# A change to a kernel

A Trainium2 kernel in Tile. Each change is traced through the code before it is run; then its result is given, and at the end why.

## The inputs

From the reference program:

~~~python
D_MODEL = 1024
BATCH = 1
SEQ = 512
DEPTH = 2
DEC_BATCH = 8
DEC_SEQ = 8
PAST_LEN = 1024
PAGE_SIZE = 128
N_EVEN = (DEPTH + 1) // 2
N_ODD = DEPTH // 2
A_WIDTH = D_MODEL // 2
CHUNK = 128
A_GROUPS = 4
A_GROUP_DIM = A_WIDTH // A_GROUPS
B_HEADS = 4
B_QK_DIM = 64
B_V_DIM = 2 * B_QK_DIM
B_WIDTH = B_HEADS * B_V_DIM
IN_EVEN_WIDTH = 2 * A_WIDTH + 2 * B_HEADS * 2 * B_QK_DIM + B_WIDTH
Q_BLOCK = 128
SCALE = B_QK_DIM ** -0.5
SSM_GROUP = 16
SSM_GROUPS = D_MODEL // SSM_GROUP
SSM_STATE = 64
D_FF = ((8 * D_MODEL // 3 + 255) // 256) * 256
EPS = 1e-6
kernel_name = 'hybrid_sgu_diffattn_s5_step'
_first_inputs = setup_inputs
_narrow_inputs = setup_inputs
~~~

The reference program's inputs, by name, type and shape:

~~~text
x_prompt: float32 [1, 512, 1024]
x_sample: float32 [8, 8, 1024]
cache_k: float32 [1, 80, 128, 4, 128]
cache_v: float32 [1, 80, 128, 4, 128]
page_table: int32 [8, 8]
state_ssm_re: float32 [1, 8, 64, 64]
state_ssm_im: float32 [1, 8, 64, 64]
norm_mix: float32 [2, 1024]
norm_ffn: float32 [2, 1024]
norm_final: float32 [1024]
w_in_even: float32 [1, 1024, 2560]
w_out_even: float32 [1, 1024, 1024]
sgu_norm: float32 [1, 512]
sgu_w: float32 [1, 4, 128, 128]
sgu_b: float32 [1, 4, 128]
lambda_q1: float32 [1, 64]
lambda_k1: float32 [1, 64]
lambda_q2: float32 [1, 64]
lambda_k2: float32 [1, 64]
attn_subln: float32 [1, 128]
ssm_a_re: float32 [1, 64, 64]
ssm_a_im: float32 [1, 64, 64]
ssm_log_dt: float32 [1, 64]
ssm_b_re: float32 [1, 64, 64, 16]
ssm_b_im: float32 [1, 64, 64, 16]
ssm_c_re: float32 [1, 64, 16, 64]
ssm_c_im: float32 [1, 64, 16, 64]
ssm_d: float32 [1, 1024]
w_glu: float32 [1, 1024, 2048]
b_glu: float32 [1, 2048]
w_ffn_in: float32 [2, 1024, 5632]
w_ffn_out: float32 [2, 2816, 1024]
~~~

## The kernel

This version passes the check below. Parts that the changes do not touch are left out, as marked.

~~~python
import math
from contextlib import ExitStack
import concourse.bass as bass
import concourse.tile as tile
from concourse import mybir
from concourse._compat import with_exitstack
from concourse.masks import make_identity
F32 = mybir.dt.float32
F32R = mybir.dt.float32r
I32 = mybir.dt.int32
AF = mybir.ActivationFunctionType
ALU = mybir.AluOpType
AX = mybir.AxisListType
P = 128
NT = 576
NP = 512
HF = 288
DM = 1024
KD = 8
FF = 2816
NF = 22
EPS = 1e-6
NB = 8
NCH = 72
NR, NA, NPG, NWR = 42, 19, 6, 2
FPARTS = ((0, 6), (6, 6), (12, 6), (18, 4))
class Driver:
    def __init__(self):
        self.sides = []
    def add(self, gen, pace):
        s = [gen, pace, 0.0]
        self.sides.append(s)
        return s
    def tick(self, amount=1.0):
        for s in list(self.sides):
            s[2] += s[1] * amount
            while s[2] >= 1.0 and s in self.sides:
                s[2] -= 1.0
                self.step(s)
    def step(self, s):
        try:
            next(s[0])
        except StopIteration:
            self.sides.remove(s)
    def drain(self, *which):
        todo = [s for s in self.sides if not which or s in which]
        while any(s in self.sides for s in todo):
            for s in todo:
                if s in self.sides:
                    self.step(s)
@with_exitstack
def kernel_body(ctx, tc, I, O, stop=None, dbg=None):
    nc = tc.nc
    V, A, G, PE, SP = nc.vector, nc.scalar, nc.gpsimd, nc.tensor, nc.sync
    cp = ctx.enter_context(tc.tile_pool(name="cp", bufs=1))
    wr = ctx.enter_context(tc.tile_pool(name="wr", bufs=NWR))
    wh = ctx.enter_context(tc.tile_pool(name="wh", bufs=2))
    ring = ctx.enter_context(tc.tile_pool(name="ring", bufs=NR))
    ap = ctx.enter_context(tc.tile_pool(name="ap", bufs=NA))
    pg = ctx.enter_context(tc.tile_pool(name="pg", bufs=NPG))
    sm = ctx.enter_context(tc.tile_pool(name="sm", bufs=6))
    rp = ctx.enter_context(tc.tile_pool(name="rp", bufs=1))
    pm = ctx.enter_context(tc.tile_pool(name="pm", bufs=3, space=bass.MemoryType.PSUM))
    ps = ctx.enter_context(tc.tile_pool(name="ps", bufs=5, space=bass.MemoryType.PSUM))
    dp = ctx.enter_context(tc.tile_pool(name="dp", bufs=1, space=bass.MemoryType.DRAM))
    cnt = [0]
    def nm(s):
        cnt[0] += 1
        return f"{s}_{cnt[0]}"
    def blk(name, shape=(P, NT), dt=F32):
        return ring.tile(list(shape), dt, tag="ring", name=nm(name))
    def ablk(name, shape=(P, NT), dt=F32):
        return ap.tile(list(shape), dt, tag="ap", name=nm(name))
    def small(name, n, dt=F32):
        return sm.tile([P, n], dt, tag=f"sm{n}", name=nm(name))
    def bank(name, shape=(P, 512)):
        return ps.tile(list(shape), F32, tag="bank", name=nm(name))
    def mbank(name):
        return pm.tile([P, 512], F32, tag="mm", name=nm(name))
    def const(name, shape, dt=F32):
        return cp.tile(list(shape), dt, tag=name, name=name)
    def half(t, hf):
        return t[:, HF * hf:HF * hf + HF]
    def h2(t):
        return t.rearrange("p (h c) -> p h c", h=2)
    def f32(t):
        return t.bitcast(F32)
    drv = Driver()
    ident = const("ident", [P, P])
    make_identity(nc, ident)
# ... lines 91 to 98 left out
    NV = r0
# ... lines 100 to 106 left out
    for hf in range(2):
        for i in range(5):
            n = P if i < 4 else 64
            src = I["x_prompt"][0, P * i:P * i + P] if i < 4 else I["x_sample"].rearrange("b t d -> (b t) d")
            xt[i][hf] = blk("xt", (P, 512))
            SP.dma_start(out=xt[i][hf][0:n], in_=src[:, 512 * hf:512 * hf + 512])
    def rsqrt(v, n, parts=P):
        ii = small("rsi", n, I32)[0:parts]
        V.tensor_scalar(ii, v.bitcast(I32), 1, None, op0=ALU.logical_shift_right)
# ... lines 116 to 125 left out
    def rstd_from(ssq, n, dim, parts=P):
        v = small("var", n)[0:parts]
        V.tensor_scalar(v, ssq, 1.0 / dim, EPS, op0=ALU.mult, op1=ALU.add)
        return rsqrt(v, n, parts)
    def bcast_rows(rstd):
        pb = [bank("rbp"), bank("rbq")]
        rb = rp.tile([P, NT], F32, tag="rb", name=nm("rb"))
        for i in range(5):
# ... lines 134 to 136 left out
            c = P * (i % 4)
            PE.matmul(pb[i // 4][:, c:c + n], lhsT=ones[0:n, :], rhs=dg[0:n, 0:n], start=True, stop=True)
            if i == 1:
                A.copy(rb[:, 0:256], pb[0][:, 0:256])
        A.copy(rb[:, 256:512], pb[0][:, 256:512])
        A.copy(rb[:, 512:NT], pb[1][:, 0:64])
        return rb
    def split(src, scale=None):
        hi = blk("hi", dt=F32R)
        lo = blk("lo", dt=F32R)
        if scale is None:
            A.copy(hi, src)
            V.tensor_tensor(lo, src, f32(hi), op=ALU.subtract)
        else:
            A.activation(hi, src, AF.Copy, scale=scale)
            V.scalar_tensor_tensor(lo, src, scale, f32(hi), op0=ALU.mult, op1=ALU.subtract)
        return hi, lo
    units = []
    def unit(pairs, nk, body, key=None):
        units.append(dict(w=pairs, nk=nk, body=body))
    def raw_load(u):
        t = wr.tile([P, 8, 256], F32, tag="raw", name=nm("raw"))
        o = 0
        for ap, k0, c0, n in u["load"]:
            nk = u["lnk"]
            SP.dma_start(out=t[:, 0:nk, o:o + n],
                         in_=ap[P * k0:P * (k0 + nk), c0:c0 + n].rearrange("(k p) c -> p k c", p=P))
            o += n
        u["raw"] = t
        return t
    def wsplit(raw, nk, o, lo_eng=None):
        hi = wh.tile([P, 8, P], F32R, tag="wh", name=nm("wh"))
        lo = wh.tile([P, 8, P], F32R, tag="wl", name=nm("wl"))
        src = raw[:, 0:nk, o:o + P]
        A.copy(hi[:, 0:nk], src)
        (lo_eng or V).tensor_tensor(lo[:, 0:nk], src, f32(hi[:, 0:nk]), op=ALU.subtract)
        return hi, lo
    def unit_mm(hl, xs, nk, evac, kmajor):
        hi, lo = hl
        pts = {}
        def mm(k, hf):
            if k == 0:
                pts[hf] = mbank("acc")
            xh, xl = xs[k]
            for wi, (w, x) in enumerate(((hi, xh), (hi, xl), (lo, xh))):
                PE.matmul(pts[hf][:, 0:HF], lhsT=w[:, k, :], rhs=half(x, hf),
                          start=(k == 0 and wi == 0), stop=(k == nk - 1 and wi == 2))
# ... lines 184 to 187 left out
                if k % 2 == 1:
                    yield
            for hf in range(2):
                evac(hf, pts[hf][:, 0:HF])
        else:
            for hf in range(2):
                for k in range(nk):
                    mm(k, hf)
                    if k == nk // 2:
                        yield
                yield
                evac(hf, pts[hf][:, 0:HF])
    class Stream:
        def __init__(self):
            self.q = []
            self.nl = 0
            self.nsp = 0
            self.done = 0
        def push(self, parts, nk, xs, evac, kmajor=False):
            ld = dict(load=parts, lnk=nk)
            for j in range(2):
                self.q.append(dict(ld=ld, j=j, nk=nk, xs=xs, evac=evac[j], km=kmajor and j == 0))
        def prefetch(self):
            while self.nl < len(self.q) and self.nl < self.done + 2 * NWR:
                u = self.q[self.nl]
                if u["j"] == 0:
                    raw_load(u["ld"])
                self.nl += 1
            while self.nsp < len(self.q) and self.nsp < self.done + 2:
                u = self.q[self.nsp]
                u["hl"] = wsplit(u["ld"]["raw"], u["nk"], P * u["j"], G if self.nsp < 2 else None)
                self.nsp += 1
        def run(self, upto):
            while self.done < upto:
                self.prefetch()
                u = self.q[self.done]
                for _ in unit_mm(u["hl"], u["xs"], u["nk"], u["evac"], u["km"]):
                    drv.tick()
                self.done += 1
    W = Stream()
    w_in = I["w_in_even"][0]
    gx = [None] * KD
    qT = [None] * 4
    kT = [None] * 4
    vbT = [None] * 4
    vT = [None] * 4
    uT = [None] * 4
    def ev_scaled(dst, i):
        def f(hf, pt):
            if hf == 0:
                dst[i] = blk("proj")
            V.tensor_tensor(half(dst[i], hf), pt, half(st0.need(), hf), op=ALU.mult)
        return f
    def push_in(dst, c0, j):
        W.push([(w_in, 0, c0 + 256 * j, 256)], KD, gx, [ev_scaled(dst, 2 * j), ev_scaled(dst, 2 * j + 1)],
               kmajor=(dst is qT and j == 0))
    for j in range(2):
        push_in(qT, 1024, j)
        push_in(kT, 1536, j)
        push_in(vbT, 2048, j)
    for dst, c0 in ((vT, 512), (uT, 0)):
        for j in range(2):
            push_in(dst, c0, j)
    W.prefetch()
    dX = [dp.tile([P, NT], F32, name=f"dX{k}") for k in range(KD)]
    ssq0 = small("ssq0", 10)
    V.memset(ssq0, 0.0)
    for hf in range(2):
        for i in range(5):
            n = P if i < 4 else 64
            junk = blk("junk", (P, 512))
            A.activation(junk[0:n], xt[i][hf][0:n], AF.Square, accum_out=ssq0[0:n, 2 * i + hf:2 * i + hf + 1])
    for k in range(KD):
        hf, c = k // 4, (k % 4) * P
        pa, pb = (bank("xT"), bank("xU")) if k % 2 == 0 else (mbank("xT"), bank("xU"))
        for i in range(4):
            PE.transpose(pa[:, P * i:P * i + P], xt[i][hf][:, c:c + P], ident)
        PE.transpose(pb[:, 0:64], xt[4][hf][0:64, c:c + P], ident[0:64, 0:64])
        hi = blk("gxh", dt=F32R)
        lo = blk("gxl", dt=F32R)
        x0 = blk("x")
        gk = g_mix0[:, k:k + 1]
        for pt, cs in ((pa, slice(0, NP)), (pb[:, 0:64], slice(NP, NT))):
            A.activation(hi[:, cs], pt, AF.Copy, scale=gk)
            V.scalar_tensor_tensor(lo[:, cs], pt, gk, f32(hi[:, cs]), op0=ALU.mult, op1=ALU.subtract)
            V.tensor_copy(x0[:, cs], pt)
        A.dma_start(out=dX[k], in_=x0)
        gx[k] = (hi, lo)
    class Stat0:
        rb = None
        def steps(self):
            yield
            s5 = small("s5", 5)
            V.tensor_reduce(s5, ssq0.rearrange("p (i h) -> p i h", h=2), axis=AX.X, op=ALU.add)
            r = rstd_from(s5, 5, DM)
            yield
            yield
            self.rb = bcast_rows(r)
        def start(self):
            self.gen = drv.add(self.steps(), 1.0)
        def need(self):
            if self.rb is None:
                drv.drain(self.gen)
            return self.rb
    st0 = Stat0()
    st0.start()
    def rows_out(srcT, h, po, smp):
        tp = bank("rows")
        for i in range(4):
            PE.transpose(tp[:, P * i:P * i + P], srcT[h][:, P * i:P * i + P], ident)
        tq = bank("rowt")
        PE.transpose(tq[0:64, 0:P], srcT[h][:, NP:NT], ident)
        t = blk("rows", (P, 4, P))
        A.copy(t, tp.rearrange("p (i d) -> p i d", i=4))
        V.tensor_copy(smp[:, h, :], tq[0:64, 0:P])
        SP.dma_start(out=po[0, 0].rearrange("(i p) h d -> h p i d", p=P)[h], in_=t)
        return t
    Vh = [None] * 4
    kn = ablk("kn", (P, 4, 64))
    Vs = ablk("Vs", (64, 4, P))
    ks = ablk("ks", (64, 4, P))
    def krows(h):
        V.tensor_copy(kn[:, h, :], kT[h][:, NP:NT])
        rows_out(kT, h, O[2], ks)
        if h == 3:
            SP.dma_start(out=O[4][0].rearrange("b t h d -> (b t) h d"), in_=ks)
    def vrows(h):
        Vh[h] = rows_out(vbT, h, O[3], Vs)
        if h == 3:
            SP.dma_start(out=O[5][0].rearrange("b t h d -> (b t) h d"), in_=Vs)
    sgn_b = blk("sgn_b", (P, 512))
    A.dma_start(out=sgn_b, in_=I["sgu_norm"][0:1].partition_broadcast(P).rearrange("p o d -> p (o d)"))
    sb_b = blk("sb_b", (P, 4, P))
    A.dma_start(out=sb_b, in_=I["sgu_b"][0:1].partition_broadcast(P).rearrange("p o g t -> p (o g) t"))
    sub_b = const("sub_b", [P, P])
    A.dma_start(out=sub_b, in_=I["attn_subln"][0:1].partition_broadcast(P).rearrange("p o d -> p (o d)"))
    lamt = blk("lamt", (P, 256))
    for n, key in enumerate(("lambda_q1", "lambda_k1", "lambda_q2", "lambda_k2")):
        A.dma_start(out=lamt[:, 64 * n:64 * n + 64], in_=I[key][0:1].partition_broadcast(P).rearrange("p o d -> p (o d)"))
    sgw = blk("sgw", (P, 4, P))
    A.dma_start(out=sgw, in_=I["sgu_w"][0].rearrange("g t s -> t g s"))
    ptt = blk("ptt", (P, 64, 2), I32)
    A.dma_start(out=ptt, in_=I["page_table"].rearrange("a b -> (a b)").bitcast(I32)
                .rearrange("(n two) -> n two", two=2).partition_broadcast(P))
    LAM0 = 0.8 - 0.6 * math.exp(-0.3 * 0)
    lamp = small("lamp", P)
    V.tensor_tensor(lamp.rearrange("p (a c) -> p a c", a=2), lamt.rearrange("p (a b c) -> p a b c", a=2, b=2)[:, :, 0, :],
                    lamt.rearrange("p (a b c) -> p a b c", a=2, b=2)[:, :, 1, :], op=ALU.mult)
    lams = const("lams", [P, 4])
    V.tensor_reduce(lams[:, 0:2], lamp.rearrange("p (a c) -> p a c", a=2), axis=AX.X, op=ALU.add)
    A.activation(lams[:, 0:2], lams[:, 0:2], AF.Exp)
    V.scalar_tensor_tensor(lams[:, 2:3], lams[:, 0:1], LAM0, lams[:, 1:2], op0=ALU.add, op1=ALU.subtract)
    V.tensor_scalar(lams[:, 3:4], lams[:, 2:3], -1.0, None, op0=ALU.mult)
    neglam = lams[:, 3:4]
    V.tensor_scalar(sub_b, sub_b, 1.0 - LAM0, None, op0=ALU.mult)
    cmask = const("cmask", [P, P])
    G.memset(cmask, 0.0)
    G.affine_select(out=cmask, in_=cmask, compare_op=ALU.is_ge, fill=-1e30, base=0, pattern=[[-1, P]], channel_multiplier=1)
    wps = bank("wps")
    for g in range(4):
        PE.transpose(wps[:, P * g:P * g + P], sgw[:, g, :], ident)
    WT = blk("WT", (P, 4, P))
    A.copy(WT, wps.rearrange("p (g t) -> p g t", g=4))
    G.affine_select(out=WT, in_=WT, compare_op=ALU.is_ge, fill=0.0, base=0, pattern=[[0, 4], [1, P]], channel_multiplier=-1)
    ri = const("ri", [P, 8], I32)
    G.iota(ri[:, 0:1], pattern=[[0, 1]], base=0, channel_multiplier=1)
    V.tensor_scalar(ri[:, 1:2], ri[:, 0:1], 7, None, op0=ALU.bitwise_and)
    V.tensor_scalar(ri[:, 2:3], ri[:, 0:1], 4, 1, op0=ALU.logical_shift_right, op1=ALU.bitwise_and)
    V.tensor_scalar(ri[:, 3:4], ri[:, 0:1], 3, 1, op0=ALU.logical_shift_right, op1=ALU.bitwise_and)
    V.tensor_scalar(ri[:, 4:5], ri[:, 0:1], 5, None, op0=ALU.logical_shift_right)
    rf = const("rf", [P, 8])
    V.tensor_copy(rf[:, 0:5], ri[:, 0:5])
    V.scalar_tensor_tensor(rf[:, 5:6], rf[:, 2:3], 8.0, rf[:, 1:2], op0=ALU.mult, op1=ALU.add)
    V.scalar_tensor_tensor(rf[:, 5:6], rf[:, 4:5], 16.0, rf[:, 5:6], op0=ALU.mult, op1=ALU.add)
    V.tensor_scalar(rf[:, 6:7], neglam, 1.0, None, op0=ALU.subtract)
    V.tensor_tensor(rf[:, 6:7], rf[:, 6:7], rf[:, 3:4], op=ALU.mult)
    V.tensor_scalar(rf[:, 6:7], rf[:, 6:7], 1.0, None, op0=ALU.add)
    sgn = rf[:, 6:7]
    coli = blk("coli", (P, P), I32)
    G.iota(coli, pattern=[[1, P]], base=0, channel_multiplier=0)
    colf = blk("colf", (P, P))
    V.tensor_copy(colf, coli)
    csel = const("csel", [P, 64])
    V.tensor_scalar(csel, colf[:, 0:64], rf[:, 5:6], None, op0=ALU.is_equal)
    maskw = const("maskw", [P, 14, 8])
    mtmp = small("mtmp", P, I32)
# ... lines 374 to 401 left out
    bps = bank("bps")
    PE.matmul(bps[0:64, 0:256], lhsT=r8.rearrange("p a b -> p (a b)"), rhs=w8.rearrange("p g a b -> p (g a b)"), start=True, stop=True)
    BD = blk("BD", (64, 4, 64))
    V.tensor_tensor(BD, bps[0:64, 0:256].rearrange("p (g c) -> p g c", g=4),
                    bmask.rearrange("p a b -> p (a b)").unsqueeze(1).to_broadcast([64, 4, 64]), op=ALU.mult)
    oT = [None] * 4
    ao = [None] * 8
    def prompt_attn(heads):
        def probs(h, i):
            n = P * (i + 1)
            es = []
            sums = small("sums", 2)
            for e in range(2):
                sp = bank("S")
                PE.matmul(sp[:, 0:n], lhsT=qT[h][64 * e:64 * e + 64, P * i:P * i + P],
                          rhs=kT[h][64 * e:64 * e + 64, 0:n], start=True, stop=True)
                V.tensor_tensor(sp[:, n - P:n], sp[:, n - P:n], cmask, op=ALU.add)
                m = small("m", 1)
# ... lines 420 to 439 left out
        def values(h, i, at, o):
            op = bank("O")
            for j in range(i + 1):
                PE.matmul(op[:, 0:P], lhsT=at[:, P * j:P * j + P], rhs=Vh[h][:, j, :],
                          start=(j == 0), stop=(j == i))
            V.tensor_copy(o[:, P * i:P * i + P], op[:, 0:P])
        def normed(h, o):
            sq = blk("osq", (P, 512))
            G.tensor_tensor(sq, o, o, op=ALU.mult)
            ss = small("oss", 4)
            V.tensor_reduce(ss, sq.rearrange("p (i d) -> p i d", i=4), axis=AX.X, op=ALU.add)
            r = rstd_from(ss, 4, P)
            o4 = o.rearrange("p (i d) -> p i d", i=4)
            V.tensor_tensor(o4, o4, sub_b.unsqueeze(1).to_broadcast([P, 4, P]), op=ALU.mult)
            V.tensor_tensor(o4, o4, r.unsqueeze(2).to_broadcast([P, 4, P]), op=ALU.mult)
        def out(h, o):
            tp = bank("oTp")
            for i in range(4):
                PE.transpose(tp[:, P * i:P * i + P], o[:, P * i:P * i + P], ident)
            oT[h] = blk("oT")
            A.copy(oT[h][:, 0:NP], tp)
        todo = [(h, i) for h in heads for i in range(4)]
        pr, at, o = {}, {}, {}
# ... lines 463 to 474 left out
                if i == 3:
                    normed(h, o[h])
                yield
            if 0 <= t - 4 < len(todo) and todo[t - 4][1] == 3:
                h = todo[t - 4][0]
                out(h, o.pop(h))
                yield
    def sample_attn():
        Qz = [ablk("Qz", (P, 2, NB, 32)) for _ in range(2)]
        for t in Qz:
            G.memset(t, 0.0)
        for h in range(4):
            for e in range(2):
                for par in range(2):
                    dst = Qz[h // 2][64 * e:64 * e + 64, h % 2, :, 16 * par + 8 * e:16 * par + 8 * e + 8]
                    dst = dst.rearrange("p (bp two) q -> p bp two q", two=2)[:, :, par, :]
                    src = qT[h][64 * e:64 * e + 64, NP:NT].rearrange("p (bp two q) -> p bp two q", two=2, q=8)[:, :, par, :]
                    V.tensor_copy(dst, src)
        OS = [ablk("OS", (P, 4, P)) for _ in range(2)]
        atn = ablk("atn", (64, 4, 80))
        G.memset(atn, 0.0)
        ckr = I["cache_k"][0].rearrange("n t h d -> (n t) (h d)")
        cvr = I["cache_v"][0].rearrange("n t h d -> (n t) (h d)")
        def gather(src, b, j, name):
            t = pg.tile([P, 512], F32, tag="pg", name=nm(name))
            G.indirect_dma_start(out=t, out_offset=None, in_=src,
                                 in_offset=bass.IndirectOffsetOnAxis(ap=pidx[:, 8 * b + j:8 * b + j + 1], axis=0))
            return t
        for bp in range(4):
            S = []
            mx = small("mx", 3)
            for c in range(2):
                sp = bank("ssc")
                for b2 in range(2):
                    b = 2 * bp + b2
                    pages = [gather(ckr, b, 4 * c + j, "kpg") for j in range(4)]
                    KT = []
                    for h in range(4):
                        tp = bank("ktp")
                        for j in range(4):
                            PE.transpose(tp[:, P * j:P * j + P], pages[j][:, P * h:P * h + P], ident)
                        kt = ablk("kt", (P, 512))
                        if h % 2 == 0:
                            A.copy(kt, tp)
                        else:
                            V.tensor_copy(kt, tp)
                        KT.append(kt)
                        yield
                    for h in range(4):
                        PE.matmul(sp[32 * h:32 * h + 32, :], lhsT=Qz[h // 2][:, h % 2, b, :], rhs=KT[h],
                                  start=(b2 == 0), stop=(b2 == 1), tile_position=(0, 32 * h))
                    yield
                V.reduce_max(mx[:, c:c + 1], sp, axis=AX.X)
                s = ablk("S", (P, 512))
                A.copy(s, sp)
                S.append(s)
            sp = bank("ssn")
            for b2 in range(2):
                for h in range(4):
                    PE.matmul(sp[32 * h:32 * h + 32, 0:64], lhsT=Qz[h // 2][:, h % 2, 2 * bp + b2, :], rhs=kn[:, h, :],
                              start=(b2 == 0), stop=(b2 == 1), tile_position=(0, 32 * h))
            sn = small("sn", 64)
            V.tensor_tensor(sn, sp[:, 0:64], maskw[:, 6 - 2 * bp:14 - 2 * bp, :].rearrange("p a b -> p (a b)"), op=ALU.add)
            V.reduce_max(mx[:, 2:3], sn, axis=AX.X)
            nmx = small("nmx", 1)
            V.reduce_max(nmx, mx, axis=AX.X)
            V.tensor_scalar(nmx, nmx, -0.125, None, op0=ALU.mult)
            sums = small("ssum", 3)
            for c in range(2):
                A.activation(S[c], S[c], AF.Exp, bias=nmx, scale=0.125, accum_out=sums[:, c:c + 1])
            A.activation(sn, sn, AF.Exp, bias=nmx, scale=0.125, accum_out=sums[:, 2:3])
            yield
            st = small("st", 1)
            V.tensor_reduce(st, sums, axis=AX.X, op=ALU.add)
            rc = small("src", 1)
            V.reciprocal(rc, st)
            V.tensor_tensor(rc, rc, sgn, op=ALU.mult)
            C = small("C", 64)
            V.tensor_scalar(C, csel, rc, None, op0=ALU.mult)
            yield
            tp = bank("satp")
            for c in range(8):
                PE.matmul(tp[:, 64 * c:64 * c + 64], lhsT=S[c // 4][:, P * (c % 4):P * (c % 4) + P], rhs=C, start=True, stop=True)
                if c == 3:
                    yield
            at = ablk("sat")
            G.memset(at[:, 512:528], 0.0)
            A.copy(at[:, 0:512], tp)
            tp = bank("satn")
            PE.matmul(tp[0:64, 0:64], lhsT=sn, rhs=C, start=True, stop=True)
            V.tensor_copy(atn[:, bp, 0:64], tp[0:64, 0:64])
            yield
            for b2 in range(2):
                b = 2 * bp + b2
                ob = bank("so")
                for j in range(8):
                    vp = gather(cvr, b, j, "vpg")
                    for h in range(4):
                        PE.matmul(ob[32 * h:32 * h + 32, 0:P], lhsT=at[:, 64 * j + 16 * h:64 * j + 16 * h + 32],
                                  rhs=vp[:, P * h:P * h + P], start=(j == 0), stop=(j == 7), tile_position=(0, 32 * h))
                    if j % 2 == 1:
                        yield
                A.copy(OS[b // 4][:, b % 4, :], ob[:, 0:P])
                yield
        for n in range(2):
            ob = bank("son")
            for j in range(4):
                b = 4 * n + j
                for h in range(4):
                    PE.matmul(ob[32 * h:32 * h + 32, P * j:P * j + P], lhsT=atn[:, b // 2, 16 * h:16 * h + 32],
                              rhs=Vs[:, h, :], start=True, stop=True, tile_position=(0, 32 * h))
            V.tensor_tensor(OS[n].rearrange("p a b -> p (a b)"), OS[n].rearrange("p a b -> p (a b)"), ob, op=ALU.add)
            yield
        for o in OS:
            sq = ablk("osq", (P, 4, P))
            G.tensor_tensor(sq, o, o, op=ALU.mult)
            ss = small("oss", 4)
            V.tensor_reduce(ss, sq, axis=AX.X, op=ALU.add)
            r = rstd_from(ss, 4, P)
            G.tensor_tensor(o, o, sub_b.unsqueeze(1).to_broadcast([P, 4, P]), op=ALU.mult)
            V.tensor_tensor(o, o, r.unsqueeze(2).to_broadcast([P, 4, P]), op=ALU.mult)
            yield
        while oT[3] is None:
            yield
        for n, o in enumerate(OS):
            tp = bank("soT")
            for j in range(4):
                PE.transpose(tp[:, P * j:P * j + P], o[:, j, :], ident)
            for h in range(4):
                for b2 in range(2):
                    src = tp.rearrange("p (bp two c) -> p bp two c", bp=2, two=2)[:, :, b2, 32 * h + 8 * b2:32 * h + 8 * b2 + 8]
                    dst = oT[h][:, NP + 32 * n:NP + 32 * n + 32].rearrange("p (bp two q) -> p bp two q", bp=2, two=2)[:, :, b2, :]
                    V.tensor_copy(dst, src)
            yield
    vn = []
    def v_norm():
        gv = vT
        for f in range(4):
            A.activation(gv[f], vT[f], AF.Gelu_apprx_tanh)
        ss = small("vss", 5)
        V.memset(ss, 0.0)
        for i in range(5):
            n = P if i < 4 else 64
            tp = bank("vtm")
            for f in range(4):
                PE.transpose(tp[0:n, P * f:P * f + P], gv[f][:, P * i:P * i + n], ident)
            t = blk("vn", (P, 512))
            V.tensor_copy(t[0:n], tp[0:n])
            junk = blk("junk", (P, 512))
            A.activation(junk[0:n], tp[0:n], AF.Square, accum_out=ss[0:n, i:i + 1])
            vn.append(t)
            yield
        r = rstd_from(ss, 5, 512)
        for i in range(5):
            n = P if i < 4 else 64
            V.scalar_tensor_tensor(vn[i][0:n], vn[i][0:n], r[0:n, i:i + 1], sgn_b[0:n], op0=ALU.mult, op1=ALU.mult)
            yield
        SP.dma_start(out=O[6][0].rearrange("b t d -> (b t) d"), in_=vn[4][0:64])
    def sgu():
        for g in range(4):
            u = uT[g]
            A.activation(u, u, AF.Gelu_apprx_tanh)
            pa, pb = bank("sg"), bank("sh")
            for i in range(4):
                PE.matmul(pa[:, P * i:P * i + P], lhsT=vn[i][:, P * g:P * g + P], rhs=WT[:, g, :], start=True, stop=True)
            PE.matmul(pb[:, 0:64], lhsT=vn[4][0:64, P * g:P * g + P], rhs=BD[:, g, :], start=True, stop=True)
            t = blk("sgt")
            V.tensor_tensor(t[:, 0:NP].rearrange("p (n t) -> p n t", n=4), pa.rearrange("p (n t) -> p n t", n=4),
                            sb_b[:, g, :].unsqueeze(1).to_broadcast([P, 4, P]), op=ALU.add)
            V.tensor_tensor(t[:, NP:NT].rearrange("p (n t) -> p n t", n=8), pb[:, 0:64].rearrange("p (n t) -> p n t", n=8),
                            sb_b[:, g, 0:8].unsqueeze(1).to_broadcast([P, 8, 8]), op=ALU.add)
            V.tensor_tensor(t, t, u, op=ALU.mult)
            ao[g] = split(t)
            yield
    def nat_view(t):
        return t.rearrange("p (h n t) -> p h n t", h=2, t=8)
    class Stat:
        def __init__(self):
            self.acc = rp.tile([P, 640], F32, tag="acc", name=nm("acc"))
            G.memset(self.acc[:, NT:640], 0.0)
            self.n = 0
            self.rb = None
            self.gen = None
        def add(self, x):
            if self.n == 0:
                A.activation(self.acc[:, 0:NT], x, AF.Square)
            else:
                q = blk("sq")
                A.activation(q, x, AF.Square)
                G.tensor_tensor(self.acc[:, 0:NT], self.acc[:, 0:NT], q, op=ALU.add)
            self.n += 1
        def tm(self):
            pb = bank("ssq")
            for i in range(5):
                PE.matmul(pb[:, i:i + 1], lhsT=self.acc[:, P * i:P * i + P], rhs=ones[:, 0:1], start=True, stop=True)
            return rstd_from(pb[:, 0:5], 5, DM)
        def steps(self):
            yield
            r = self.tm()
            yield
            yield
            self.rb = bcast_rows(r)
        def start(self):
            self.gen = drv.add(self.steps(), 1.0)
        def need(self):
            if self.rb is None:
                drv.drain(self.gen)
            return self.rb
    w_out = I["w_out_even"][0]
    xa = [None] * KD
    x1 = [None] * KD
    gx1 = [None] * KD
    st1 = Stat()
    def newx():
        return blk("x")
    def ev_a(m):
        def f(hf, pt):
            V.tensor_tensor(half(xa[m], hf), pt, half(xa[m], hf), op=ALU.add)
        return f
    def ev_o(m):
        def f(hf, pt):
            if hf == 0:
                x1[m] = newx()
            V.tensor_tensor(x1[m].rearrange("p (t h n) -> p h n t", t=8, h=2)[:, hf],
                            pt.rearrange("p (n t) -> p n t", t=8), nat_view(xa[m])[:, hf], op=ALU.add)
            if hf == 0:
                return
            gx1[m] = split(x1[m], g_ffn0[:, m:m + 1])
            st1.add(x1[m])
        return f
    xs_a, xs_o = [None] * 4, [None] * 4
    for mp in range(4):
        W.push([(w_out, 0, 256 * mp, 256)], 4, xs_a, [ev_a(2 * mp), ev_a(2 * mp + 1)])
    for mp in range(4):
        W.push([(w_out, 4, 256 * mp, 256)], 4, xs_o, [ev_o(2 * mp), ev_o(2 * mp + 1)])
    def side(gen, pace):
        return drv.add(gen, pace)
    W.run(6)
    for h in (0, 1):
        vrows(h)
    pat = side(prompt_attn((0, 1)), 1.3)
    for h in (0, 1):
        krows(h)
    W.run(12)
    for h in (2, 3):
        vrows(h)
        krows(h)
    samp = side(sample_attn(), 2.3)
    drv.drain(pat)
    pat = side(prompt_attn((2, 3)), 0.9)
    W.run(16)
    vno = side(v_norm(), 0.5)
    W.run(20)
    drv.drain(pat, vno)
    sg = side(sgu(), 1.0)
    drv.drain(sg)
    xs_a[:] = ao[0:4]
    for m in range(KD):
        xa[m] = blk("xa")
        tc.keep_in_program_order(SP.dma_start(out=xa[m], in_=dX[m]))
        if m % 2 == 1:
            W.run(20 + m + 1)
    drv.drain()
    for h in range(4):
        ao[4 + h] = split(oT[h])
    xs_o[:] = ao[4:8]
    if dbg and stop == "p2":
        for j in range(8):
            dbg(f"aoh{j}", ao[j][0])
            dbg(f"aol{j}", ao[j][1])
    if stop == "p2":
        return
    W.run(36)
    if stop == "p3":
        for j in range(8):
            dbg(f"x{j}", x1[j])
        return
    def push_ffn(l, gx, stat, xin, ev_last):
        wi, wo = I["w_ffn_in"][l], I["w_ffn_out"][l]
        cur = list(xin)
        nxt = {}
        for pi, (f0, nf) in enumerate(FPARTS):
            hs = [None] * nf
            sg = {}
            def ev_gate(f, sg=sg):
                def fn(hf, pt):
                    if hf == 0:
                        sg[f] = blk("tg")
                    t = sg[f]
                    V.tensor_tensor(half(t, hf), pt, half(stat.need(), hf), op=ALU.mult)
                    if hf == 1:
                        A.activation(t, t, AF.Silu)
                return fn
            def ev_up(f, hs=hs, sg=sg):
                def fn(hf, pt):
                    if hf == 0:
                        hs[f] = blk("tu")
                    t = hs[f]
                    V.tensor_tensor(half(t, hf), pt, half(stat.need(), hf), op=ALU.mult)
                    if hf == 1:
                        V.tensor_tensor(t, t, sg.pop(f), op=ALU.mult)
                        hs[f] = split(t)
                return fn
            def ev_mid(m):
                def fn(hf, pt):
                    if hf == 0:
                        nxt[m] = newx()
                    V.tensor_tensor(half(nxt[m], hf), pt, half(cur[m], hf), op=ALU.add)
                    if hf == 1:
                        cur[m] = nxt[m]
                return fn
            def ev_fin(m):
                def fn(hf, pt):
                    ev_last(m, hf, pt, cur[m])
                return fn
# ... lines 790 to 794 left out
    dG = [dp.tile([P, 8, P], F32, name=f"dG{k}") for k in range(KD)]
    dF = [dp.tile([P, 8, P], F32, name=f"dF{k}") for k in range(KD)]
    dZ = [dp.tile([8, 16, 240], F32, name=f"dZ{k}") for k in range(KD)]
    dL = [dp.tile([P, 8, P], F32, name=f"dL{k}") for k in range(KD)]
    dT = [dp.tile([P, 2, 512], F32, name=f"dT{k}") for k in range(4)]
    pp8 = const("pp8", [P, 3, 32])
    x2i = const("x2i", [P, NB, 64])
    MAGIC = 12582912.0
    def rnd(dst, src, scale):
        V.tensor_scalar(dst, src, scale, MAGIC, op0=ALU.mult, op1=ALU.add)
        V.tensor_scalar(dst, dst, MAGIC, None, op0=ALU.subtract)
    def expf(dst, src):
        n = 64
        xb = ablk("exb", (P, 9, 64))
        xi = iter(range(9))
        def small(name, n, dt=F32):
            t = xb[:, next(xi), :]
            return t if dt == F32 else t.bitcast(dt)
# ... lines 813 to 823 left out
        V.tensor_scalar(p, p, 1.0, None, op0=ALU.add)
        qi = small("eqi", n, I32)
        V.tensor_scalar(qi, q, 127.0, None, op0=ALU.add)
        V.tensor_scalar(qi, qi, 23, None, op0=ALU.logical_shift_left)
        V.tensor_tensor(dst, p, qi.bitcast(F32), op=ALU.mult)
    def sincos(sd, cd, th):
        n = 64
        xb = [ablk("scb", (P, 9, 64)) for _ in range(2)]
        xi = iter(range(18))
        def small(name, n, dt=F32):
            i = next(xi)
            return xb[i // 9][:, i % 9, :]
# ... lines 836 to 848 left out
        V.tensor_tensor(sn, sn, m, op=ALU.mult)
# ... lines 850 to 852 left out
        V.tensor_tensor(z, r, r, op=ALU.mult)
        t = small("stt", n)
        V.tensor_scalar(t, z, -1.9515295891e-4, 8.3321608736e-3, op0=ALU.mult, op1=ALU.add)
        V.tensor_tensor(t, t, z, op=ALU.mult)
        V.scalar_tensor_tensor(t, t, -1.6666654611e-1, z, op0=ALU.add, op1=ALU.mult)
        si = small("ssi", n)
        V.scalar_tensor_tensor(si, t, 1.0, r, op0=ALU.add, op1=ALU.mult)
        u = small("suu", n)
        V.tensor_scalar(u, z, 2.443315711809948e-5, -1.388731625493765e-3, op0=ALU.mult, op1=ALU.add)
        V.tensor_tensor(u, u, z, op=ALU.mult)
# ... lines 863 to 865 left out
        V.tensor_scalar(ci, u, 1.0, None, op0=ALU.add)
        w = small("sww", n)
        V.tensor_tensor(sd, si, cn, op=ALU.mult)
        V.tensor_tensor(w, ci, sn, op=ALU.mult)
        V.tensor_tensor(sd, sd, w, op=ALU.add)
        w2 = small("sw2", n)
        V.tensor_tensor(cd, ci, cn, op=ALU.mult)
        V.tensor_tensor(w2, si, sn, op=ALU.mult)
        V.tensor_tensor(cd, cd, w2, op=ALU.subtract)
    def cmul(E, dr, di, ar, ai, br, bi, tmp, conj=False):
        E.tensor_tensor(tmp[0], ar, br, op=ALU.mult)
        E.tensor_tensor(tmp[1], ai, bi, op=ALU.mult)
        E.tensor_tensor(tmp[2], ar, bi, op=ALU.mult)
        E.tensor_tensor(tmp[3], ai, br, op=ALU.mult)
        E.tensor_tensor(dr, tmp[0], tmp[1], op=ALU.subtract)
        E.tensor_tensor(di, tmp[2], tmp[3], op=ALU.add)
    def pp_view(t):
        return t.rearrange("p (k par pr) -> p k par pr", k=8, par=2)
    def s5_prep():
# ... lines 885 to 902 left out
        L = ablk("L", (P, 8, 64))
# ... lines 904 to 906 left out
        V.tensor_tensor(th, aim, dt, op=ALU.mult)
        V.tensor_tensor(t0, are, dt, op=ALU.mult)
# ... lines 909 to 913 left out
        PU = [ablk("PU", (P, 9, 64)) for _ in range(2)]
# ... lines 915 to 927 left out
        V.tensor_tensor(t0, are, are, op=ALU.mult)
        V.tensor_tensor(t1, aim, aim, op=ALU.mult)
        V.tensor_tensor(t0, t0, t1, op=ALU.add)
        V.reciprocal(t1, t0)
        V.tensor_scalar(t2, PU[0][:, 1, :], 1.0, None, op0=ALU.subtract)
        V.tensor_tensor(t0, t2, are, op=ALU.mult)
        V.tensor_tensor(t3, PU[1][:, 1, :], aim, op=ALU.mult)
        V.tensor_tensor(t0, t0, t3, op=ALU.add)
        V.tensor_tensor(fr, t0, t1, op=ALU.mult)
        V.tensor_tensor(t0, PU[1][:, 1, :], are, op=ALU.mult)
        V.tensor_tensor(t3, t2, aim, op=ALU.mult)
        V.tensor_tensor(t0, t0, t3, op=ALU.subtract)
        V.tensor_tensor(fi, t0, t1, op=ALU.mult)
        V.tensor_tensor(e8, er, er, op=ALU.mult)
        V.tensor_tensor(e8, e8, e8, op=ALU.mult)
        V.tensor_tensor(e8, e8, e8, op=ALU.mult)
# ... lines 944 to 950 left out
        for par in range(2):
            rows = slice(64 * par, 64 * par + 64)
            for dst, src in ((pp8[:, 0, :], e8), (pp8[:, 1, :], PU[0][:, 8, :]), (pp8[:, 2, :], PU[1][:, 8, :]),
                             (ph[:, 0, :], cs), (ph[:, 1, :], sn)):
                V.tensor_copy(dst[rows].rearrange("p (k pr) -> p k pr", k=8), pp_view(src)[rows, :, par, :])
        wpt = ablk("wp", (P, 2, 6, 32))
        wp = [wpt[:, c] for c in range(2)]
        m0, m1, m2 = (t0[:, 0:32], t1[:, 0:32], t2[:, 0:32])
        def unit_len(i):
            V.tensor_tensor(m0, wp[0][:, i, :], wp[0][:, i, :], op=ALU.mult)
            V.tensor_tensor(m1, wp[1][:, i, :], wp[1][:, i, :], op=ALU.mult)
            V.tensor_tensor(m0, m0, m1, op=ALU.add)
            V.tensor_scalar(m0, m0, -0.5, 1.5, op0=ALU.mult, op1=ALU.add)
            for c in range(2):
                V.tensor_tensor(wp[c][:, i, :], wp[c][:, i, :], m0, op=ALU.mult)
# ... lines 966 to 976 left out
        for kk in range(4):
# ... lines 978 to 986 left out
            for c in range(2):
                SP.dma_start(out=dT[kk][:, c, :], in_=tb[c].rearrange("p a n -> p (a n)"))
        def load_bc(hf):
            br = ablk("braw", (P, 32, 16))
            for c, key in enumerate(("ssm_b_re", "ssm_b_im")):
                SP.dma_start(out=br[64 * c:64 * c + 64], in_=I[key][0, 32 * hf:32 * hf + 32].rearrange("g p c -> p g c"))
            cs_ = ablk("cst", (P, 4, P))
            for c, key in enumerate(("ssm_c_re", "ssm_c_im")):
                SP.dma_start(out=cs_[:, :, 64 * c:64 * c + 64],
                             in_=I[key][0, 32 * hf:32 * hf + 32].rearrange("(k g) c p -> (g c) k p", k=4))
            return br, cs_
# ... lines 998 to 1011 left out
        V.tensor_tensor(dq3, dq3, eye16.unsqueeze(1).to_broadcast([P, 16, 16]), op=ALU.mult)
        for k in range(KD):
# ... lines 1014 to 1040 left out
            for hh in range(2):
                gs = slice(g0 + 4 * hh, g0 + 4 * hh + 4)
                js = slice(4 * hh, 4 * hh + 4)
                def outer(E1, E2, nd, X, Y, PWr, PWi, name):
                    f = ablk(name, (P, 4, nd, 16))
                    t = ablk("ft", (P, 4, nd, 16))
                    sh = [P, 4, nd, 16]
                    E1.tensor_tensor(f, X[:, js, :].unsqueeze(2).to_broadcast(sh),
                                     PWr[:, 0:nd, gs].rearrange("p d g -> p g d").unsqueeze(3).to_broadcast(sh), op=ALU.mult)
                    E2.tensor_tensor(t, Y[:, js, :].unsqueeze(2).to_broadcast(sh),
                                     PWi[:, 0:nd, gs].rearrange("p d g -> p g d").unsqueeze(3).to_broadcast(sh), op=ALU.mult)
                    V.tensor_tensor(f, f, t, op=ALU.add)
                    return f
                f = outer(V, G, 9, Cx, Cy, PU[0], PU[1], "Fn")
                SP.dma_start(out=dF[k][:, js, :], in_=f[:, :, 1:9, :].rearrange("p g d c -> p g (d c)"))
                gn = outer(V, G, 8, Bx, By, PU[0], PU[1], "Gn")
                yield
                for q in range(4):
                    j = 4 * hh + q
                    PE.matmul(kp[32 * q:32 * q + 32, hh, :], lhsT=Bx[:, j:j + 2, :].rearrange("p g c -> p (g c)"),
                              rhs=f[:, q, 0:8, :].rearrange("p d c -> p (d c)"), start=True, stop=True, tile_position=(0, 32 * q))
                tp = bank("gT")
                for q in range(4):
                    PE.transpose(tp[:, P * q:P * q + P], gn[:, q, :, :].rearrange("p d c -> p (d c)"), ident)
                gt = ablk("gt", (P, 4, P))
                A.copy(gt, tp.rearrange("p (g c) -> p g c", g=4))
                SP.dma_start(out=dG[k][:, js, :], in_=gt)
                yield
            kr = ablk("kr", (P, 2, P))
            A.copy(kr, kp)
            V.tensor_tensor(kr[:, :, 0:16], kr[:, :, 0:16], dq[:, k, :, :], op=ALU.add)
            for q in range(4):
                SP.dma_start(out=dZ[k].rearrange("(par pr) c n -> pr c par n", par=2)[q][:, :, 112:240], in_=kr[32 * q:32 * q + 16])
            yield
            for t in range(8):
                SP.dma_start(out=dL[k][16 * t:16 * t + 16], in_=dZ[k][:, :, 16 * t:16 * t + P].rearrange("g c n -> c g n"))
            yield
    x2 = [None] * KD
    U = [None] * KD
# ... lines 1080 to 1083 left out
    def ev_x2(m, hf, pt, xold):
        if hf == 0:
            x2[m] = newx()
        n = x2[m]
        V.tensor_tensor(half(n, hf), pt, half(xold, hf), op=ALU.add)
        if hf == 0:
            return
        xg = blk("xg")
        A.activation(xg, n, AF.Copy, scale=g_mix1[:, m:m + 1])
        st2.add(n)
        drv.add(u_steps(m, xg), 1.0)
    def u_steps(m, xg):
        yield
# ... lines 1097 to 1116 left out
    st1.start()
    W.run(n0 + 4)
    prep = drv.add(s5_prep(), 0.4)
    W.run(len(W.q))
    drv.drain()
    if stop == "p4":
        for j in range(8):
# ... lines 1124 to 1138 left out
    def ev_z2(m):
        def f(hf, pt):
            if hf == 0:
                zs[m] = blk("z2")
            A.activation(half(zs[m], hf), pt, AF.Sigmoid, bias=b_glu[:, 8 + m:9 + m])
        return f
    def ev_z1(m):
        def f(hf, pt):
            t = zs[m]
            V.scalar_tensor_tensor(half(t, hf), pt, b_glu[:, m:m + 1], half(t, hf), op0=ALU.add, op1=ALU.mult)
            if hf == 0:
                return
            x3[m] = newx()
            V.tensor_tensor(x3[m], x2[m], zs.pop(m), op=ALU.add)
            gx3[m] = split(x3[m], g_ffn1[:, m:m + 1])
            st3.add(x3[m])
        return f
# ... lines 1156 to 1159 left out
    def s5_load(k):
        def pair(src, name):
            ts = [ablk(name, (P, 4, P)) for _ in range(2)]
            for hf in range(2):
                SP.dma_start(out=ts[hf], in_=src[:, 4 * hf:4 * hf + 4, :])
            return ts
        gk = pair(dG[k], "Gk")
        fk = pair(dF[k], "Fk")
        tk = pair(dL[k], "Tk")
        if k % 2 == 0:
            for c in range(2):
                t = ablk("tabk", (P, 8, 64))
                SP.dma_start(out=t.rearrange("p a n -> p (a n)"), in_=dT[k // 2][:, c, :])
                tabs[k // 2, c] = t
        par[k] = (gk, fk, tk)
    def s5_v(k):
        u = U[k]
        V.tensor_tensor(u, u, ru.unsqueeze(1).to_broadcast([P, 8, NCH]), op=ALU.mult)
        gk = par[k][0]
        vp = [mbank("vp") for _ in range(2)]
        for ri in range(2):
            for pr in range(4):
                for pa in range(2):
                    PE.matmul(vp[ri][64 * pa:64 * pa + 64, NCH * pr:NCH * pr + NCH],
                              lhsT=gk[pa][:, pr, 64 * ri:64 * ri + 64], rhs=u[:, 4 * pa + pr, :],
                              start=True, stop=True, tile_position=(0, 64 * pa))
        vt = blk("Vt", (P, 2, 4, NCH))
        for ri in range(2):
# ... lines 1188 to 1200 left out
        def rot(src):
            t1 = blk("rt1", (P, 2, 4, 64))
            t2 = blk("rt2", (P, 2, 4, 64))
            V.tensor_tensor(t1, src, cb.unsqueeze(1).to_broadcast(sh), op=ALU.mult)
            G.tensor_tensor(t2, src, sb.unsqueeze(1).to_broadcast(sh), op=ALU.mult)
            return t1, t2
# ... lines 1207 to 1223 left out
    def s5_y(k, x2k):
        gk, fk, tk = par.pop(k)
        yp = [bank("yp") for _ in range(2)]
        for j in range(8):
            o = yp[j // 4][0:NCH, P * (j % 4):P * (j % 4) + P]
            PE.matmul(o, lhsT=U[k][:, j, :], rhs=tk[j // 4][:, j % 4, :], start=True, stop=False)
            PE.matmul(o, lhsT=x2k[:, j, :], rhs=fk[j // 4][:, j % 4, :], start=False, stop=True)
        ys = [blk("ys", (NCH, 4, 8, 16)) for _ in range(2)]
        for jh in range(2):
# ... lines 1233 to 1236 left out
    def s5_out(k, ys):
        g = blk("yg")
        for hf in range(2):
            yt = bank("yT")
            for t in range(4):
                PE.transpose(yt[:, NCH * t:NCH * t + NCH], ys[hf][:, t, :, :].rearrange("p j c -> p (j c)"), ident[0:NCH, 0:NCH])
            A.activation(half(g, hf), yt[:, 0:HF], AF.Gelu_apprx_tanh)
        if dbg and stop == "p5":
            dbg(f"x{k}", g)
        yg[k] = split(g)
# ... lines 1247 to 1259 left out
    def states_out():
# ... lines 1261 to 1272 left out
        V.tensor_tensor(t1, t1, vs, op=ALU.add)
# ... lines 1274 to 1287 left out
        for c in range(2):
            SP.dma_start(out=O[9 + c][0].rearrange("b g p -> (b g) p").rearrange("(i r) p -> r i p", r=P), in_=so[:, :, 64 * c:64 * c + 64])
        tp = bank("finT")
        PE.transpose(tp[0:64, 0:P], fin, ident)
        fo = blk("fo", (64, P))
        A.copy(fo, tp[0:64, 0:P])
        for c in range(2):
            SP.dma_start(out=O[7 + c][0, 0], in_=fo[:, 64 * c:64 * c + 64])
    drv.add(states_out(), 0.25)
    if stop == "p5":
        drv.drain()
        return
    W.run(len(W.q))
    if stop == "p6":
        drv.drain()
        for j in range(8):
            dbg(f"x{j}", x3[j])
# ... lines 1305 to 1308 left out
    def fin_steps(m, xg):
        yield
        yield
        tp, tq = bank("foT"), bank("foS")
        for i in range(4):
            PE.transpose(tp[:, P * i:P * i + P], xg[:, P * i:P * i + P], ident)
        PE.transpose(tq[0:64, 0:P], xg[:, NP:NT], ident)
        yo[m] = blk("yo", (P, 4, P))
        A.copy(yo[m], tp.rearrange("p (i c) -> p i c", i=4))
        V.tensor_copy(yso[m // 4][:, m % 4, :], tq[0:64, 0:P])
    x4 = {}
    def ev_x4(m, hf, pt, xold):
# ... lines 1321 to 1330 left out
        st4.add(n)
        drv.add(fin_steps(m, xg), 1.0)
    push_ffn(1, gx3, st3, x3, ev_x4)
    st3.start()
    W.run(len(W.q))
    drv.drain()
    r4 = st4.tm()
    for m in range(KD):
        if m % 2 == 0:
            V.tensor_tensor(yo[m], yo[m], r4[:, 0:4].unsqueeze(2).to_broadcast([P, 4, P]), op=ALU.mult)
        else:
            for i in range(4):
                A.activation(yo[m][:, i, :], yo[m][:, i, :], AF.Copy, scale=r4[:, i:i + 1])
        SP.dma_start(out=O[0][0].rearrange("(i p) d -> p i d", p=P)[:, :, P * m:P * m + P], in_=yo[m])
    for hf in range(2):
        V.tensor_scalar(yso[hf], yso[hf], r4[0:64, 4:5], None, op0=ALU.mult)
        SP.dma_start(out=O[1].rearrange("b t d -> (b t) d")[:, 512 * hf:512 * hf + 512], in_=yso[hf].rearrange("p a c -> p (a c)"))
_INS = ['x_prompt', 'x_sample', 'cache_k', 'cache_v', 'page_table', 'state_ssm_re', 'state_ssm_im',
        'norm_mix', 'norm_ffn', 'norm_final', 'w_in_even', 'w_out_even', 'sgu_norm', 'sgu_w', 'sgu_b',
# ... lines 1350 to 1352 left out
_OUTS = [((1, 512, 1024), 'float32'), ((8, 8, 1024), 'float32'),
# ... lines 1354 to 1358 left out
def _build(tc, args, **kw):
    kernel_body(tc, dict(zip(_INS, args)), args[len(_INS):], **kw)
def kernel(**inputs):
# ... lines 1362 to 1368 left out
    for name in _INS:
# ... lines 1370 to 1373 left out
        args.append(nc.dram_tensor(f"in_{name}_dram", a.shape, _mybir.dt.from_np(a.dtype), kind="ExternalInput").ap())
    for i, (shape, dtype) in enumerate(_OUTS):
        dt = _mybir.dt.from_np(_np.dtype(dtype))
        args.append(nc.dram_tensor(f"out_{i}_dram", shape, dt, kind="ExternalOutput").ap())
# ... lines 1378 to 1382 left out
~~~

## The check

Each version is built for the chip and then run in the instruction-level simulator with its race detector on. The run must end, and the outputs must be finite and agree with the reference within bounds. A version can fail by a data race, a semaphore race, a deadlock, NaN or inf, wrong values, a read of memory that it has not written, or a refusal by the build. The simulator fills memory that was never written with NaN and refuses most reads of bytes that still belong to an earlier tile. Tile gives a tile its slot at its first write; tiles of one tag take their slots in the order in which the code first writes them, while other ready work may be reordered; a deadlock over slots is found when the kernel is built. The race detector takes semaphore waits and drains, with what follows from them, as order. Queue order serves between TensorE's matmuls and transposes, except in the row-tile case below; on another engine it does not order a compute instruction's write after an earlier compute instruction's read, whatever the distance. It also counts as data races, when nothing orders them, two engines on one PSUM bank and 32-partition quadrant, reads included; two matmuls from different row tiles of one tiling mode into one bank and quadrant; and two Pool instructions in which different Q7 cores both read or both write the same 16 partitions, the cores being counted from each operand's start partition. A wait on an engine's compute instruction covers its earlier compute instructions. Most reads of SBUF or PSUM bytes last written under another tensor's name are refused, padding included.

## Change 1, to the kernel above

~~~diff
--- before.py
+++ after.py
@@ -23,6 +23,7 @@
 NB = 8
 NCH = 72
 NR, NA, NPG, NWR = 42, 19, 6, 2
+SP0, SP1 = 1.4, 1.2
 FPARTS = ((0, 6), (6, 6), (12, 6), (18, 4))
 class Driver:
     def __init__(self):
@@ -241,11 +242,7 @@
     def push_in(dst, c0, j):
         W.push([(w_in, 0, c0 + 256 * j, 256)], KD, gx, [ev_scaled(dst, 2 * j), ev_scaled(dst, 2 * j + 1)],
                kmajor=(dst is qT and j == 0))
-    for j in range(2):
-        push_in(qT, 1024, j)
-        push_in(kT, 1536, j)
-        push_in(vbT, 2048, j)
-    for dst, c0 in ((vT, 512), (uT, 0)):
+    for dst, c0 in ((qT, 1024), (kT, 1536), (vbT, 2048), (vT, 512), (uT, 0)):
         for j in range(2):
             push_in(dst, c0, j)
     W.prefetch()
@@ -303,18 +300,22 @@
         SP.dma_start(out=po[0, 0].rearrange("(i p) h d -> h p i d", p=P)[h], in_=t)
         return t
     Vh = [None] * 4
-    kn = ablk("kn", (P, 4, 64))
-    Vs = ablk("Vs", (64, 4, P))
-    ks = ablk("ks", (64, 4, P))
+    smp = {}
     def krows(h):
-        V.tensor_copy(kn[:, h, :], kT[h][:, NP:NT])
-        rows_out(kT, h, O[2], ks)
+        if h == 0:
+            smp["kn"] = ablk("kn", (P, 4, 64))
+            smp["ks"] = ablk("ks", (64, 4, P))
+        V.tensor_copy(smp["kn"][:, h, :], kT[h][:, NP:NT])
+        rows_out(kT, h, O[2], smp["ks"])
         if h == 3:
-            SP.dma_start(out=O[4][0].rearrange("b t h d -> (b t) h d"), in_=ks)
+            SP.dma_start(out=O[4][0].rearrange("b t h d -> (b t) h d"), in_=smp["ks"])
     def vrows(h):
-        Vh[h] = rows_out(vbT, h, O[3], Vs)
+        if h == 0:
+            smp["Vs"] = ablk("Vs", (64, 4, P))
+        Vh[h] = rows_out(vbT, h, O[3], smp["Vs"])
         if h == 3:
-            SP.dma_start(out=O[5][0].rearrange("b t h d -> (b t) h d"), in_=Vs)
+            SP.dma_start(out=O[5][0].rearrange("b t h d -> (b t) h d"), in_=smp["Vs"])
+            smp["done"] = True
     sgn_b = blk("sgn_b", (P, 512))
     A.dma_start(out=sgn_b, in_=I["sgu_norm"][0:1].partition_broadcast(P).rearrange("p o d -> p (o d)"))
     sb_b = blk("sb_b", (P, 4, P))
@@ -528,6 +529,9 @@
                 s = ablk("S", (P, 512))
                 A.copy(s, sp)
                 S.append(s)
+            while kT[3] is None or "kn" not in smp:
+                yield
+            kn = smp["kn"]
             sp = bank("ssn")
             for b2 in range(2):
                 for h in range(4):
@@ -576,6 +580,9 @@
                         yield
                 A.copy(OS[b // 4][:, b % 4, :], ob[:, 0:P])
                 yield
+        while "done" not in smp:
+            yield
+        Vs = smp["Vs"]
         for n in range(2):
             ob = bank("son")
             for j in range(4):
@@ -709,23 +716,22 @@
         W.push([(w_out, 4, 256 * mp, 256)], 4, xs_o, [ev_o(2 * mp), ev_o(2 * mp + 1)])
     def side(gen, pace):
         return drv.add(gen, pace)
-    W.run(6)
+    W.run(4)
+    samp = side(sample_attn(), SP0)
+    W.run(8)
+    for h in range(4):
+        krows(h)
+    W.run(10)
     for h in (0, 1):
         vrows(h)
-    pat = side(prompt_attn((0, 1)), 1.3)
-    for h in (0, 1):
-        krows(h)
+    pat = side(prompt_attn((0, 1, 2, 3)), SP1)
     W.run(12)
     for h in (2, 3):
         vrows(h)
-        krows(h)
-    samp = side(sample_attn(), 2.3)
-    drv.drain(pat)
-    pat = side(prompt_attn((2, 3)), 0.9)
     W.run(16)
     vno = side(v_norm(), 0.5)
     W.run(20)
-    drv.drain(pat, vno)
+    drv.drain(vno)
     sg = side(sgu(), 1.0)
     drv.drain(sg)
     xs_a[:] = ao[0:4]
~~~

### Trace

1. The hunks, in order.
- `SP0, SP1 = 1.4, 1.2`: two pacing numbers for the driver.
- `push_in` order: from q0 k0 vb0 q1 k1 vb1 to q q k k vb vb, then v and u. Units 0-3 are qT, 4-7 kT, 8-11 vbT, 12-15 vT, 16-19 uT.
- `kn`, `Vs`, `ks` become entries of `smp`, made in `krows(0)` and `vrows(0)`; tag "ap". `smp["done"]` is set in `vrows(3)`.
- `sample_attn`: two polling loops, one before bank "ssn", one before "son".
- Schedule: sample side after unit 4, krows after 8, vrows(0,1) after 10, one prompt side over four heads at 1.2, vrows(2,3) after 12. The mid drain of `pat` goes, and the later drain names `vno` only.

2. Unit numbering. Each `push` appends two queue entries, so `W.run(4)` ends with qT[0..3] evacuated and `W.run(8)` with kT[0..3]. `W.run(10)` gives vbT[0], vbT[1], and `W.run(12)` gives vbT[2], vbT[3]. `kmajor=(dst is qT and j == 0)` still selects unit 0. The consumers of v and u still follow 16 and 20. Weight columns travel with dst through `c0 + 256 * j`, so no column changes owner.

3. Is qT complete when `sample_attn` builds Qz? The generator first runs at a tick inside unit 4. Its copies read `qT[h][..., NP:NT]` for h 0..3, written by `ev_scaled` halves in units 0-3. All four exist; Tile records the read-after-write dependency. Closed.

4. First poll: `while kT[3] is None or "kn" not in smp`. At `blk("proj")` on hf 0, kT[3] is non-None while its second half is unwritten, so that clause alone would be weak. The second clause is stronger: "kn" is set in `krows(0)`, after `W.run(8)`, and `for h in range(4): krows(h)` contains no `drv.tick`. The generator therefore resumes only after kn[:, 0..3, :] is all written. No use of kn as a missing name: `kn = smp["kn"]` precedes `rhs=kn[:, h, :]` in every bp trip. A trip before the poll has 2x2x5 = 20 yields; units 4-7 give 16 ticks x 1.4 = 22.4 steps, so the poll is really reached and spins a step or two without holding a bank: both `sp` banks were copied into `S`.

5. Second poll: `"done" not in smp`. vrows(3) sets it after the last `V.tensor_copy(smp[:, h, :], ...)` into Vs. Inside `rows_out` the parameter is named `smp` and is the tile, while `krows` and `vrows` see the dictionary; the parameter shadows only there. The outer drivers reach vrows(3) without draining samp, so the poll cannot spin for ever.

6. prompt_attn over heads 0..3 starts when Vh[0] and Vh[1] exist. Could it reach head 2 before vrows(2)? From unit 10 to 12 there are 2 units x 4 ticks = 8 ticks, 9.6 steps. `todo` index 8 begins head 2; at least one yield is printed per trip, and lines 463-474 are left out. Ten steps cannot plausibly span eight trips if the left-out lines also yield; even with one yield a trip, `values` trails `probs`. Head 2's q and k exist already, so only Vh is in question. Closed as far as the printed lines allow.

7. The dropped `drv.drain(pat)`. Who needs oT? `split(oT[h])` follows `drv.drain()`, which ends every side. `sample_attn` has `while oT[3] is None: yield`, and heads go in order, so oT[0..2] exist by then. The full drain steps samp and pat in turn, so the poll ends.

8. Tag "ap", 19 slots. In program order the sample side holds Qz 2, OS 2, atn 1, S 2, at most 4-5 kt, then sat; with kn, ks, Vs about 15. The later first write of kn, Vs moves them behind Qz in order, yet none waits on a tile written after them. Closed.

9. PSUM "bank", 5 slots. New concurrency: vrows(2,3) takes two ("rows", "rowt") while samp and pat both hang at yields, and sgu takes two while pat is unfinished. Samp holds at most one at a yield: ssc, satp or so; each ktp is copied out before its yield. A prompt bank held at a yield would make four. Fits, the prompt's own hold being left out.

10. Tag "ring", 42 slots, is the tight one. Fixed until unit 19: gx 16, sgn_b, sb_b, WT, BD: 20. After unit 12: q 4, k 4, Vh 4, so 32 plus probabilities. vT adds 4, uT 4, vn 5. Question: does the slower prompt side overflow it?

11. Rough run, assuming three yields a trip. Ticks from unit 10: at 24 (unit 16) 28.8 steps, trip 9.6: 20 + vT 4 + q,k 4 + Vh 3 + oT 1 + o about 1 = 33, plus about three probability tiles. At 32: trip 12.8: 24 + uT 2 + vn 4 + q,k 2 + Vh 2 + oT 2 + o 1 = 37, plus three. At 36: trip 14.4: 24 + 3 + 5 + 2 + 1 + 2 + 2 = 39, plus two or three. At 40: trip 16: 24 + 4 + 5 + Vh 1 + oT 3 + o 1 = 38, plus two. The peak lies near 42; the earlier schedule was about one head further on. After unit 19 gx frees 16, so sgu's eight split tiles and xa's eight fit.

12. That sum rests on left-out lines of prompt_attn, so it gives a risk and no certain overflow. Step 11's counts are program-order occupancy: tiles reuse slots as readers end, and at 42 or below it still builds.

13. Races: every new access is under a Tile pool tile, with the same engines (V copies, PE reads, SP stores). kn, Vs and ks are fully written on the partitions read: kn 128, Vs 64 rows, and the "son" matmul takes 64 rows of atn and Vs. The Trainium skill's PSUM page warns about row tiles sharing a bank; in the matmuls that pass `tile_position` the row stays 0, so their tile positions differ only in the column quadrants.

14. Weighing: the dataflow closes everywhere. The riskiest new accesses are kn and Vs, closed by `"kn" not in smp` after an untickable krows loop and by `"done"`. The residual fault is a ring-slot deadlock at build near units 17-20, possible but not shown by printed lines. The forecast is a pass.

Verdict before the run: it passes the check (chance of passing: 68 in 100).

### Result

The version passed the check.

## Why change 1 passed

A near version read memory that it had not written, or went out of bounds:

~~~text
RuntimeError: Attempt to read data for sbuf tensor kn_70_301 (id: 61) accessed memory that's potentially conflicting with
  - kt_153_772 (line 74, id: 136)
~~~

From that version to this one:

~~~diff
--- before.py
+++ after.py
@@ -301,16 +301,20 @@
         return t
     Vh = [None] * 4
-    kn = ablk("kn", (P, 4, 64))
-    Vs = ablk("Vs", (64, 4, P))
-    ks = ablk("ks", (64, 4, P))
+    smp = {}
     def krows(h):
-        V.tensor_copy(kn[:, h, :], kT[h][:, NP:NT])
-        rows_out(kT, h, O[2], ks)
+        if h == 0:
+            smp["kn"] = ablk("kn", (P, 4, 64))
+            smp["ks"] = ablk("ks", (64, 4, P))
+        V.tensor_copy(smp["kn"][:, h, :], kT[h][:, NP:NT])
+        rows_out(kT, h, O[2], smp["ks"])
         if h == 3:
-            SP.dma_start(out=O[4][0].rearrange("b t h d -> (b t) h d"), in_=ks)
+            SP.dma_start(out=O[4][0].rearrange("b t h d -> (b t) h d"), in_=smp["ks"])
     def vrows(h):
-        Vh[h] = rows_out(vbT, h, O[3], Vs)
+        if h == 0:
+            smp["Vs"] = ablk("Vs", (64, 4, P))
+        Vh[h] = rows_out(vbT, h, O[3], smp["Vs"])
         if h == 3:
-            SP.dma_start(out=O[5][0].rearrange("b t h d -> (b t) h d"), in_=Vs)
+            SP.dma_start(out=O[5][0].rearrange("b t h d -> (b t) h d"), in_=smp["Vs"])
+            smp["done"] = True
     sgn_b = blk("sgn_b", (P, 512))
     A.dma_start(out=sgn_b, in_=I["sgu_norm"][0:1].partition_broadcast(P).rearrange("p o d -> p (o d)"))
@@ -526,4 +530,7 @@
                 A.copy(s, sp)
                 S.append(s)
+            while kT[3] is None or "kn" not in smp:
+                yield
+            kn = smp["kn"]
             sp = bank("ssn")
             for b2 in range(2):
@@ -574,4 +581,7 @@
                 A.copy(OS[b // 4][:, b % 4, :], ob[:, 0:P])
                 yield
+        while "done" not in smp:
+            yield
+        Vs = smp["Vs"]
         for n in range(2):
             ob = bank("son")
~~~

The easiest place to break was the first `PE.matmul` with `rhs=kn[:, h, :]`, because `sample_attn` now starts after `W.run(4)` and `krows` runs only after `W.run(8)`.

The generator yields 20 times before that matmul: five per `b2`, two `b2`, two `c`. Units 4 to 7 give 16 ticks; at 1.4 the 21st step falls on tick 16 (the stored float lies just below 1.4, so only 20 steps are done after tick 15), still before `krows(0)`. By then `kT[3]` is already set by the `hf == 0` evacuation of unit 7, so that clause no longer holds the generator. Only `"kn" not in smp` does. All four `krows(h)` follow in a plain loop with no tick, so resuming finds `kn` fully written.

The near version lacked this wait. The matmul came earlier in the code than the copies into `kn`, so no earlier write gave `kn` a slot or a dependency. Its message names a read of `kn_70_301` on bytes that may conflict with `kt_153_772`, another "ap" tile. The rule, from the stated checker and Tile behaviour: a slot comes at the first write, and most reads of bytes last written under another tile's name are refused.

The `"done"` wait guards `Vs` likewise, though at these paces it passes at once: one `bp` trip takes 34 yields, and only about 44 steps happen before `vrows(3)`.

On a chip. No chip run of this version is shown, and a pass in the simulator leaves that open.

The trace in hindsight. The forecast was right. Step 4 decided it, and its 20 yields against 22.4 steps recount correctly.

Step 6, "Ten steps", is false: 8 ticks at 1.2 give 9. "at least one yield is printed per trip" is false too: the printed `yield` after `normed` sits deeper than the loop body, under a header left out.

Step 11, "24 + 3 + 5", still counts four `vT` tiles. At that tick `v_norm` has taken 6 steps and its fifth made the last `vT` read, so on the trace's own assumptions the sum is 35, not 39. "At 40" is likewise 34, and "The peak lies near 42" fails: about 40 at tick 32.

Steps 6, 9 and 11 rested on left-out lines of `prompt_attn`. The pass settles the ring and bank doubts for the build.

To carry over. When a side generator is started before the code that writes a tile it reads, count its yields against the ticks up to that write, and check that its wait tests the completed write and not a name set at a half evacuation.
